# A change to a kernel

A Trainium2 kernel in raw Bass. Each change is traced through the code before it is run; then its result is given, and at the end why.

## The inputs

From the reference program:

~~~python
D_MODEL = 1024
BATCH = 1
SEQ = 512
DEPTH = 1
HEAD_DIM = 64
SB_WIDTH = D_MODEL // 2
N_HEADS_SB = SB_WIDTH // HEAD_DIM
DSA_WIDTH = D_MODEL // 2
N_HEADS_DSA = DSA_WIDTH // HEAD_DIM
KV_DIM = HEAD_DIM
IDX_HEADS = 8
IDX_DIM = 64
INDEX_TOPK_MAX = 256
BLOCK_Q = 128
REL_BUCKETS = 32
REL_MAX_DIST = 128
N_EXPERTS = 16
N_GROUPS = 4
EXPERTS_PER_GROUP = N_EXPERTS // N_GROUPS
TOP_K = 2
D_EXPERT = D_MODEL // 2
N_MOD = 6
EPS = 1e-6
IN_SIZES = [SB_WIDTH, SB_WIDTH, SB_WIDTH,
            DSA_WIDTH, KV_DIM, KV_DIM,
            IDX_HEADS * IDX_DIM, IDX_DIM, IDX_HEADS,
            D_MODEL, D_MODEL]
N_IN = int(sum(IN_SIZES))
IN_OFFSETS = [int(o) for o in np.cumsum(IN_SIZES)[:-1]]
kernel_name = "hybrid_stickbreak_dsa_grouped_moe_adaln"
_drawn_inputs = setup_inputs
def setup_inputs(seed: int = 0) -> dict:
    key = jax.random.key(seed)
    ks = jax.random.split(key, 20)
    f32 = jnp.float32
    nrm = lambda k, shape, s: jax.random.normal(k, shape, f32) * s
    return {
        "x": nrm(ks[0], (BATCH, SEQ, D_MODEL), 1.0),
        "c": nrm(ks[1], (BATCH, D_MODEL), 1.0),
        "w_ada": nrm(ks[2], (DEPTH, D_MODEL, N_MOD * D_MODEL), 0.5 * D_MODEL ** -0.5),
        "b_ada": nrm(ks[3], (DEPTH, N_MOD * D_MODEL), 0.02),
        "norm1_g": 1.0 + nrm(ks[4], (DEPTH, D_MODEL), 0.02),
        "w_in": nrm(ks[5], (DEPTH, D_MODEL, N_IN), D_MODEL ** -0.5),
        "q_norm_g": 1.0 + nrm(ks[6], (DEPTH, HEAD_DIM), 0.02),
        "k_norm_g": 1.0 + nrm(ks[7], (DEPTH, KV_DIM), 0.02),
        "rel_bias": nrm(ks[8], (REL_BUCKETS, N_HEADS_DSA), 0.5),
        "w_o_a": nrm(ks[9], (DEPTH, SB_WIDTH, D_MODEL), SB_WIDTH ** -0.5),
        "w_o_b": nrm(ks[10], (DEPTH, DSA_WIDTH, D_MODEL), DSA_WIDTH ** -0.5),
        "w_out": nrm(ks[11], (DEPTH, D_MODEL, D_MODEL), D_MODEL ** -0.5),
        "norm2_g": 1.0 + nrm(ks[12], (DEPTH, D_MODEL), 0.02),
        "router_w": nrm(ks[13], (D_MODEL, N_EXPERTS), D_MODEL ** -0.5),
        "router_b": nrm(ks[14], (N_EXPERTS,), 0.01),
        "w_gate": nrm(ks[15], (DEPTH, N_EXPERTS, D_MODEL, D_EXPERT), D_MODEL ** -0.5),
        "w_up": nrm(ks[16], (DEPTH, N_EXPERTS, D_MODEL, D_EXPERT), D_MODEL ** -0.5),
        "w_down": nrm(ks[17], (DEPTH, N_EXPERTS, D_EXPERT, D_MODEL), D_EXPERT ** -0.5),
    }
def setup_inputs(seed=0):
    import zlib
    import numpy as np
    out = dict(_drawn_inputs(seed))
    spreads = {}
    factors = {'norm1_g': 5.329,
     'q_norm_g': 8.0,
     'k_norm_g': 8.0,
     'rel_bias': 3.441,
     'norm2_g': 3.106,
     'router_b': 3.045}
    for name, (base, spread) in spreads.items():
        noise = np.random.default_rng([zlib.crc32(name.encode()), seed]).standard_normal(out[name].shape)
        drawn = base * np.exp(spread * noise) if base else spread * noise
        out[name] = __import__('jax').numpy.asarray(drawn.astype(out[name].dtype))
    for name, factor in factors.items():
        out[name] = (out[name] * factor).astype(out[name].dtype)
    return out
~~~

## The kernel

This version passes the check below. Parts that the changes do not touch are left out, as marked.

~~~python
from contextlib import ExitStack
import numpy as np
import concourse.bass as bass
from concourse import mybir
F32 = mybir.dt.float32
F32R = mybir.dt.float32r
BF16 = mybir.dt.bfloat16
I32 = mybir.dt.int32
ALU = mybir.AluOpType
ACT = mybir.ActivationFunctionType
AX = mybir.AxisListType
P = 128
D = 1024
S = 512
KD = D // P
NT = S // P
DH = 64
HEADS = 8
HW = HEADS * DH
TOPK = min(256, S // 4)
N_EXP = 16
GROUPS = 4
EPG = N_EXP // GROUPS
F_EXP = D // 2
EPS = 1e-6
BUCKETS = 32
BUCKET_DIST = 128
BIAS_LEN = 640
SCALE = DH ** -0.5
BIG_NEG = -1.0e30
FUTURE = -3.0e38
TAKEN = -2.0e38
PASSES = S // P
C_QA, C_KA, C_VA, C_QB = 0, HW, 2 * HW, 3 * HW
C_KVB = 4 * HW
C_QI = C_KVB + 2 * DH
C_KI = C_QI + HW
C_WI = C_KI + DH
C_GA = C_WI + HEADS
C_GB = C_GA + D
RAW = 4
SPL = 3
CH = 2048
EC = 6
def bucket_onehot():
    dist = np.maximum(S - 1 - np.arange(BIAS_LEN), 0)
    exact = BUCKETS // 2
    f = np.maximum(dist, 1).astype(np.float32)
    large = exact + (np.log(f / np.float32(exact)) / np.float32(np.log(BUCKET_DIST / exact))
                     * np.float32(BUCKETS - exact)).astype(np.int32)
    b = np.where(dist < exact, dist, np.minimum(large, BUCKETS - 1))
    return (np.arange(BUCKETS)[:, None] == b[None, :]).astype(np.float32)
def hybrid_layer(nc, x, c, w_ada, b_ada, norm1_g, w_in, q_norm_g, k_norm_g, rel_bias, w_o_a, w_o_b,
                 w_out, norm2_g, router_w, router_b, w_gate, w_up, w_down, onehot, out):
    mod_d = nc.dram_tensor("mod_scratch", [2, 1, 2 * D], F32, kind="Internal").ap()
    bias_d = nc.dram_tensor("bias_scratch", [HEADS, BIAS_LEN], F32, kind="Internal").ap()
    toep_d = nc.dram_tensor("toeplitz_scratch", [P, HEADS, S], F32, kind="Internal").ap()
    BASE = 16640
    def at(name, shape, dt, kb):
        assert BASE + kb * 1024 + int(np.prod(shape[1:])) * (2 if dt == BF16 else 4) <= 229368
        return nc.alloc_sbuf_tensor_at(name, [P] + shape, dt, offset=BASE + int(kb * 1024))
    raw = [at(f"raw{i}", [CH], F32, 8 * i) for i in range(RAW)]
    w_hi = [at(f"w_hi{i}", [CH], F32R, 32 + 16 * i) for i in range(SPL)]
    w_lo = [at(f"w_lo{i}", [CH], F32R, 40 + 16 * i) for i in range(SPL)]
# ... lines 65 to 113 left out
    NG = NT * GROUPS
# ... lines 115 to 121 left out
    yacc = at("yacc", [NT, D], F32, 128)
    hgT_hi = [at(f"hgT_hi{i}", [KD, P], F32R, 144 + 4 * i) for i in range(2)]
    hgT_lo = [at(f"hgT_lo{i}", [KD, P], F32R, 152 + 4 * i) for i in range(2)]
    ye_hi = at("ye_hi", [D], F32R, 160)
    ye_lo = at("ye_lo", [D], F32R, 164)
    sel = [at(f"sel{i}", [NT, P], F32R, 168 + 2 * i) for i in range(2)]
    silu = at("silu", [F_EXP], F32, 172)
    selT = [at(f"selT{i}", [NT, P], F32R, 174 + 2 * i) for i in range(2)]
    hid = at("hid", [F_EXP], F32, 178)
    hidT_hi = at("hidT_hi", [4, P], F32R, 180)
    hidT_lo = at("hidT_lo", [4, P], F32R, 182)
    gate2 = at("gate2", [D], F32, 186)
    posm = at("posm", [NT, N_EXP], F32, 200)
    comb = at("comb", [NT, N_EXP], F32, 200.5)
    cw = [at(f"cw{i}", [NT], F32, 201 + i / 8) for i in range(2)]
    small = [202.0]
    def tiny(name, shape, dt=F32):
        kb = small[0]
        n = int(np.prod(shape)) * (2 if dt == BF16 else 4)
        small[0] = kb + (n + 31) // 32 * 32 / 1024
        return at(name, shape, dt, kb)
    ident = tiny("ident", [P])
# ... lines 144 to 146 left out
    before = tiny("before", [P])
# ... lines 148 to 162 left out
    over_f = tiny("over_f", [1])
    over = tiny("over", [1], I32)
    with ExitStack() as ctx:
        ps = [ctx.enter_context(nc.psum_tensor(f"ps{i}", [P, 512], F32)) for i in range(8)]
        def sem(name):
            return ctx.enter_context(nc.semaphore(name))
        wk = w_in[0].rearrange("(c k p) n -> c p k n", k=4, p=P)
        def cols(buf, n0, n1, nk=4):
            return buf[:, :].rearrange("p (k n) -> p k n", k=nk)[:, :, n0:n1]
        chunks = []
        def add_w(name, pieces, nk=4):
            chunks.append((name, nk, pieces))
        def add_in(name, col):
            for h in range(2):
                add_w(name, [(0, 512, wk[h][:, :, col:col + 512])])
# ... lines 178 to 208 left out
        N_RAW = len(chunks)
# ... lines 210 to 217 left out
        N_W = len(w_of)
        slot_count, fill = [0] * RAW, []
# ... lines 220 to 222 left out
        raw_in = [sem(f"raw_in{i}") for i in range(RAW)]
        chunk_split = sem("chunk_split")
        hi_ready = sem("hi_ready")
        w_used = sem("w_used")
# ... lines 227 to 238 left out
        seg_ready = sem("seg_ready")
# ... lines 240 to 254 left out
        h2T_ps, h2T_sb, r_ps, r_exp, r_sel, pos_ps, route_ok = (
            sem(n) for n in ("h2T_ps", "h2T_sb", "router_ps", "router_exp", "route_sel", "pos_ps", "route_ok"))
        r_lg = sem("router_logits")
        sel_ready, cw_ready, hg_ps, hg_hi, hg_sp, g_ps, u_ps, silu_ok, hid_ok, hidT_ps, hidT_h, hidT_sp = (
            sem(n) for n in ("sel_ready", "cw_ready", "hg_ps", "hg_hi", "hg_split", "gate_ps", "up_ps", "silu_ok", "hid_ok",
                             "hidT_ps", "hidT_hi", "hidT_split"))
        y_ps, y_hi, y_sp, selT_ps, selT_sb, sc_ps, yadd = (
            sem(n) for n in ("y_ps", "y_hi", "y_split", "selT_ps", "selT_sb", "scatter_ps", "yadd"))
        posm_ok = sem("posm_ok")
        out_sb = sem("out_sb")
        SEGS = [("ada0", 0, None), ("qa", 0, True), ("ka", 1, True), ("va", 0, False), ("qi", 1, True),
                ("ada1", 0, None), ("misc", 1, None), ("qb", 0, False), ("ada2", 1, None)]
        for half in range(2):
# ... lines 268 to 270 left out
        def seg_done(name, m):
            return 4 * seg_at[name] + m + 1
        def half_before(name):
            half = SEGS[seg_at[name]][1]
            return 4 * sum(1 for _, h, _ in SEGS[:seg_at[name]] if h == half)
        def bank(name, m):
            return ps[4 * SEGS[seg_at[name]][1] + m]
        used, n_used = [], 0
# ... lines 279 to 285 left out
        N_USED = n_used
        STEPS = [(h, i) for h in range(HEADS) for i in range(NT - 1, -1, -1)]
        OFF = [sum(S - P * j for j in range(i)) for i in range(NT)]
# ... lines 289 to 294 left out
        SIDE = [t for s_ in side for t in s_]
        UNITS = [(i, h) for i in range(NT) for h in range(HEADS)]
        block = ctx.enter_context(nc.Block())
        @block.sync
        def _(sp):
            sp.dma_start(c_col[:, :], c[0].rearrange("(k p) -> p k", p=P),
                         allow_slow_non_contiguous=True).then_inc(ld_c, 16)
            def load(n):
                if n >= RAW:
                    sp.wait_ge(chunk_split, n - RAW + 1)
                name, nk, pieces = chunks[n]
                for a, b, src in pieces:
                    sp.dma_start(cols(raw[n % RAW], a, b, nk), src).then_inc(raw_in[n % RAW], 16)
            for n in range(3):
                load(n)
            sp.dma_start(xres[:, :, :], x[0].rearrange("(t p) d -> p t d", p=P)).then_inc(ld_x, 16)
            sp.dma_start(g1row[:, :], norm1_g.partition_broadcast(P).rearrange("p a d -> p (a d)")).then_inc(ld_rows, 16)
            for n in range(3, N_RAW):
                load(n)
            def expert_loads(q6, e, b):
                gv = w_gate[0].rearrange("e (c k p) f -> e c p k f", k=4, p=P)
                uv = w_up[0].rearrange("e (c k p) f -> e c p k f", k=4, p=P)
                dv = w_down[0].rearrange("e (c k p) d -> e c p k d", k=2, p=P)
                for cc in range(EC):
                    r = (EC * b + cc) % RAW
                    sp.wait_ge(chunk_split, q6 + (EC * b + cc) - RAW + 1 + N_RAW)
                    src, nk = ((gv, 4), (uv, 4), (dv, 2))[cc // 2]
                    sp.dma_start(raw[r][:, :].rearrange("p (k n) -> p k n", k=nk),
                                 src[bass.ds(e, 1), cc % 2].rearrange("a p k n -> (a p) k n")
                                 ).then_inc(raw_in[r], 16)
            with sp.Fori(0, N_EXP // 2) as q:
                for b in range(2):
                    expert_loads(q * (2 * EC), q * 2 + b, b)
            sp.wait_ge(route_ok, 1)
            more = sp.value_load(over[0:1, 0:1], min_val=0, max_val=1)
            with sp.If(more > 0):
                with sp.Fori(1, PASSES) as p:
                    with sp.Fori(0, N_EXP // 2) as q:
                        for b in range(2):
                            expert_loads(p * (N_EXP * EC) + q * (2 * EC), q * 2 + b, b)
                sp.nop()
            ov = out[0].rearrange("(t p) d -> p t d", p=P)
            for tt in range(NT):
                sp.wait_ge(out_sb, tt + 1)
                sp.dma_start(ov[:, tt], xres[:, tt]).then_inc(st_out, 16)
            sp.wait_ge(st_out, 16 * NT)
        @block.gpsimd
        def _(pool):
            n_chain = [0]
            def link(ins):
                n_chain[0] += 1
                ins.then_inc(pool_chain, 1)
                pool.wait_ge(pool_chain, n_chain[0])
            def tri(t, fill, op, base, cm, step):
                link(pool.affine_select(out=t[:, :], in_=t[:, :], compare_op=op, fill=fill, base=base,
                                        pattern=[[step, P]], channel_multiplier=cm))
# ... lines 351 to 407 left out
            pool.dma_start(gate1[:, :], mod_d[0][:, 0:D].partition_broadcast(P).rearrange("p a d -> p (a d)")).then_inc(ld_g1, 16)
            pool.wait_ge(seg_ready, seg_done("ob1", 3))
            for dst, src in ((shift2, mod_d[0][:, D:2 * D]), (amp2, mod_d[1][:, 0:D]), (g2row, norm2_g)):
                pool.dma_start(dst[:, :], src.partition_broadcast(P).rearrange("p a d -> p (a d)")).then_inc(ld_r2, 16)
            pool.wait_ge(h2T_ps, 2 * NT)
            pool.wait_ge(r_ps, 1)
            pool.dma_start(gate2[:, :], mod_d[1][:, D:2 * D].partition_broadcast(P).rearrange("p a d -> p (a d)")).then_inc(ld_g2, 16)
        @block.tensor
        def _(pe):
            def split_ready(n):
                pe.wait_ge(chunk_split, n + 1)
            def three(o, a, b, start, stop):
                pe.matmul(o, a[0], b[1], start=start, stop=False)
                pe.matmul(o, a[1], b[0], start=False, stop=False)
                return pe.matmul(o, a[0], b[0], start=False, stop=stop)
            def wpart(w, k, n0, n1):
                s_ = w % SPL
                return (w_hi[s_][:, 512 * k + n0:512 * k + n1], w_lo[s_][:, 512 * k + n0:512 * k + n1])
# ... lines 426 to 479 left out
            H = (act_hi, act_lo)
# ... lines 481 to 508 left out
            def head(t, h, c0, c1):
                o = DH * (h % 2)
                return t[o:o + DH, h // 2, c0:c1]
# ... lines 512 to 561 left out
            AVB = {u + 2: (UNITS[u][0], UNITS[u][1] // 4) for u in range(len(UNITS)) if UNITS[u][1] % 4 == 3}
# ... lines 563 to 642 left out
            def gather(X, b, half):
                if half == 0:
                    pe.wait_ge(sel_ready, X + 1)
                if not isinstance(X, int) or X >= 1:
                    pe.wait_ge(hg_sp, 2 * X + half - 1)
                for k in range(4):
                    for tt in range(NT):
                        for n, part in enumerate((h2_hi, h2_lo)):
                            kk = 4 * half + k
                            last = pe.matmul(ps[2 + half][:, P * k:P * k + P], part[:, tt, P * kk:P * kk + P],
                                             sel[b][:, tt, :], start=(tt == 0 and n == 0), stop=(tt == NT - 1 and n == 1))
                last.then_inc(hg_ps, 1)
            def turn_sel(X, b):
                if not isinstance(X, int) or X >= 1:
                    pe.wait_ge(selT_sb, X)
                for tt in range(NT):
                    last = pe.transpose(ps[7][:, P * tt:P * tt + P], sel[b][:, tt, :].bitcast(F32), ident[:, :])
                last.then_inc(selT_ps, 1)
            def scatter(X, b, ks):
                for k in ks:
                    tt, n = k // 2, k % 2
                    if k == 0:
                        pe.wait_ge(selT_sb, X + 1)
                        pe.wait_ge(y_sp, 2 * X + 2)
                    if k >= 2:
                        pe.wait_ge(yadd, 8 * X + k - 1)
                    o = ps[5 + k % 2][:, :]
                    pe.matmul(o, selT[b][:, tt, :], ye_lo[:, 512 * n:512 * n + 512], start=True, stop=False)
                    pe.matmul(o, selT[b][:, tt, :], ye_hi[:, 512 * n:512 * n + 512], start=False, stop=True
                              ).then_inc(sc_ps, 1)
            def expert(X, b, first_, last_):
                fresh = isinstance(X, int) and X == 0
                for cc in range(4):
                    pe.wait_ge(chunk_split, EC * X + cc + 1 + N_RAW)
                    s_ = (N_W + EC * b + cc) % SPL
                    if cc == 0:
                        pe.wait_ge(hg_sp, 2 * X + 2)
                        if not fresh:
                            pe.wait_ge(silu_ok, X)
                    if cc == 2 and not fresh:
                        pe.wait_ge(hid_ok, X)
                    for k in range(4):
                        kk = 4 * (cc % 2) + k
                        m = three(ps[cc // 2][:, :], (hgT_hi[b][:, kk, :], hgT_lo[b][:, kk, :]),
                                  (w_hi[s_][:, 512 * k:512 * k + 512], w_lo[s_][:, 512 * k:512 * k + 512]),
                                  kk == 0, kk == KD - 1)
                    m.then_inc((w_used, g_ps, w_used, u_ps)[cc], 1)
                    if not first_ and cc > 0:
                        scatter(X - 1, 1 - b, ((0, 1, 2), (3, 4, 5), (6, 7))[cc - 1])
                if not last_:
                    gather(X + 1, 1 - b, 0)
                pe.wait_ge(hid_ok, X + 1)
                if not fresh:
                    pe.wait_ge(hidT_sp, X)
                for f in range(4):
                    t = pe.transpose(ps[4][:, P * f:P * f + P], hid[:, P * f:P * f + P], ident[:, :])
                t.then_inc(hidT_ps, 1)
                if not last_:
                    gather(X + 1, 1 - b, 1)
                    turn_sel(X + 1, 1 - b)
                pe.wait_ge(hidT_sp, X + 1)
                if not fresh:
                    pe.wait_ge(yadd, 8 * X)
                for cc in range(4, 6):
                    pe.wait_ge(chunk_split, EC * X + cc + 1 + N_RAW)
                    s_ = (N_W + EC * b + cc) % SPL
                    for n in range(2):
                        for k in range(2):
                            f = 2 * (cc - 4) + k
                            a = D * k + 512 * n
                            m = three(ps[5 + n][:, :], (hidT_hi[:, f, :], hidT_lo[:, f, :]),
                                      (w_hi[s_][:, a:a + 512], w_lo[s_][:, a:a + 512]), f == 0, f == 3)
                    m.then_inc((w_used, y_ps)[cc - 4], 1)
            def expert_pass(X0):
                gather(X0, 0, 0)
                gather(X0, 0, 1)
                turn_sel(X0, 0)
                expert(X0, 0, True, False)
                expert(X0 + 1, 1, False, False)
                with pe.Fori(1, N_EXP // 2 - 1) as q:
                    expert(X0 + q * 2, 0, False, False)
                    expert(X0 + q * 2 + 1, 1, False, False)
                expert(X0 + N_EXP - 2, 0, False, False)
                expert(X0 + N_EXP - 1, 1, False, True)
                scatter(X0 + N_EXP - 1, 1, range(8))
            expert_pass(0)
            pe.wait_ge(route_ok, 1)
            more = pe.value_load(over[0:1, 0:1], min_val=0, max_val=1)
            with pe.If(more > 0):
                with pe.Fori(1, PASSES) as p:
                    pe.wait_ge(yadd, p * (8 * N_EXP))
                    expert_pass(p * N_EXP)
                pe.nop()
        @block.scalar
        def _(act):
            n_chain = [0]
            def link(ins):
                n_chain[0] += 1
                ins.then_inc(act_chain, 1)
                act.wait_ge(act_chain, n_chain[0])
# ... lines 743 to 943 left out
                               accum_out=rsum[:, tt:tt + 1]).then_inc(r_exp, 1)
            def high_e(X, cc, b):
                z_ = EC * b + cc
                s_ = (N_W + z_) % SPL
                act.wait_ge(raw_in[z_ % RAW], raw_value(X, z_))
                if cc >= 3:
                    act.wait_ge(*((w_used, N_USED + 3 * X + 1), (g_ps, X + 1), (w_used, N_USED + 3 * X + 2))[cc - 3])
                elif not isinstance(X, int) or X >= 1:
                    act.wait_ge(*((u_ps, X), (w_used, N_USED + 3 * X), (y_ps, X))[cc])
                elif used[N_W + cc - SPL][0] == "seg":
                    act.wait_ge(seg_ready, used[N_W + cc - SPL][1])
                else:
                    act.wait_ge(w_used, used[N_W + cc - SPL][1])
                act.activation(w_hi[s_][:, :], raw[z_ % RAW][:, :], ACT.Copy).then_inc(hi_ready, 1)
            def raw_value(X, z_):
                b = z_ // EC
                return slot_count[z_ % RAW] + 24 * (X - b) + 16 * (z_ // RAW + 1)
            def y_high(X):
                act.wait_ge(y_ps, X + 1)
                if not isinstance(X, int) or X >= 1:
                    act.wait_ge(sc_ps, 8 * X)
                for n in range(2):
                    act.activation(ye_hi[:, 512 * n:512 * n + 512], ps[5 + n][:, :], ACT.Copy).then_inc(y_hi, 1)
            def hg_high(X, b, half):
                act.wait_ge(hg_ps, 2 * X + half + 1)
                act.activation(hgT_hi[b][:, 4 * half:4 * half + 4, :],
                               ps[2 + half][:, :].rearrange("p (k s) -> p k s", k=4), ACT.Copy).then_inc(hg_hi, 1)
            def selT_copy(X, b):
                act.wait_ge(selT_ps, X + 1)
                if not isinstance(X, int) or X >= 2:
                    act.wait_ge(sc_ps, 8 * (X - 1))
                act.activation(selT[b][:, :, :], ps[7][:, :].rearrange("p (t s) -> p t s", t=NT), ACT.Copy
                               ).then_inc(selT_sb, 1)
            def expert(X, b, first_, last_):
                if not first_:
                    y_high(X - 1)
                high_e(X, 2, b)
                high_e(X, 3, b)
                act.wait_ge(g_ps, X + 1)
                if not isinstance(X, int) or X >= 1:
                    act.wait_ge(hid_ok, X)
                act.activation(silu[:, :], ps[0][:, :], ACT.Silu).then_inc(silu_ok, 1)
                high_e(X, 4, b)
                high_e(X, 5, b)
                if not last_:
                    hg_high(X + 1, 1 - b, 0)
                act.wait_ge(hidT_ps, X + 1)
                if not isinstance(X, int) or X >= 1:
                    act.wait_ge(y_ps, X)
                act.activation(hidT_hi[:, :, :], ps[4][:, :].rearrange("p (k s) -> p k s", k=4), ACT.Copy
                               ).then_inc(hidT_h, 1)
                if not last_:
                    hg_high(X + 1, 1 - b, 1)
                    selT_copy(X + 1, 1 - b)
                    high_e(X + 1, 0, 1 - b)
                    high_e(X + 1, 1, 1 - b)
            def expert_pass(X0):
                high_e(X0, 0, 0)
                high_e(X0, 1, 0)
                hg_high(X0, 0, 0)
                hg_high(X0, 0, 1)
                selT_copy(X0, 0)
                expert(X0, 0, True, False)
                expert(X0 + 1, 1, False, False)
                with act.Fori(1, N_EXP // 2 - 1) as q:
                    expert(X0 + q * 2, 0, False, False)
                    expert(X0 + q * 2 + 1, 1, False, False)
                expert(X0 + N_EXP - 2, 0, False, False)
                expert(X0 + N_EXP - 1, 1, False, True)
                y_high(X0 + N_EXP - 1)
            expert_pass(0)
            act.wait_ge(route_ok, 1)
            more = act.value_load(over[0:1, 0:1], min_val=0, max_val=1)
# ... lines 1017 to 1021 left out
        def _(dve):
            n_chain = [0]
            def link(ins):
                n_chain[0] += 1
                ins.then_inc(dve_chain, 1)
                dve.wait_ge(dve_chain, n_chain[0])
# ... lines 1028 to 1296 left out
            def pick(X, e, b):
                if not isinstance(X, int) or X >= 2:
                    dve.wait_ge(selT_ps, X - 1)
                    dve.wait_ge(hg_ps, 2 * (X - 1))
                dve.tensor_tensor(sel[b][:, :, :], iota[:, :].unsqueeze(1).broadcast_to([P, NT, P]),
                                  posm[:, :, bass.ds(e, 1)].broadcast_to([P, NT, P]), ALU.is_equal).then_inc(sel_ready, 1)
            def pick_weight(X, e, b):
                if not isinstance(X, int) or X >= 2:
                    dve.wait_ge(yadd, 8 * (X - 1))
                dve.tensor_copy(cw[b][:, :].unsqueeze(2), comb[:, :, bass.ds(e, 1)]).then_inc(cw_ready, 1)
                dve.wait_ge(cw_ready, X + 1)
            def low_e(X, cc, b):
                z_ = EC * b + cc
                s_ = (N_W + z_) % SPL
                dve.wait_ge(hi_ready, N_W + EC * X + cc + 1)
                dve.tensor_tensor(w_lo[s_][:, :], raw[z_ % RAW][:, :], w_hi[s_][:, :].bitcast(F32), ALU.subtract
                                  ).then_inc(chunk_split, 1)
            def y_low(X):
                for n in range(2):
                    dve.wait_ge(y_hi, 2 * X + n + 1)
                    dve.tensor_tensor(ye_lo[:, 512 * n:512 * n + 512], ps[5 + n][:, :],
                                      ye_hi[:, 512 * n:512 * n + 512].bitcast(F32), ALU.subtract).then_inc(y_sp, 1)
            def hg_low(X, b, half):
                dve.wait_ge(hg_hi, 2 * X + half + 1)
                hi = hgT_hi[b][:, 4 * half:4 * half + 4, :]
                dve.tensor_tensor(hgT_lo[b][:, 4 * half:4 * half + 4, :],
                                  ps[2 + half][:, :].rearrange("p (k s) -> p k s", k=4), hi.bitcast(F32), ALU.subtract
                                  ).then_inc(hg_sp, 1)
            def adds(X, b, ks):
                for k in ks:
                    tt, n = k // 2, k % 2
                    dve.wait_ge(sc_ps, 8 * X + k + 1)
                    ya = yacc[:, tt, 512 * n:512 * n + 512]
                    dve.scalar_tensor_tensor(out=ya, in0=ps[5 + k % 2][:, :], scalar=cw[b][:, tt:tt + 1], in1=ya,
                                             op0=ALU.mult, op1=ALU.add).then_inc(yadd, 1)
            def expert(X, e, b, first_, last_):
                if not first_:
                    y_low(X - 1)
                if not last_:
                    pick(X + 1, e + 1, 1 - b)
                low_e(X, 2, b)
                low_e(X, 3, b)
                if not first_:
                    adds(X - 1, 1 - b, (0, 1, 2))
                low_e(X, 4, b)
                if not first_:
                    adds(X - 1, 1 - b, (3, 4, 5))
                low_e(X, 5, b)
                if not first_:
                    adds(X - 1, 1 - b, (6, 7))
                if not last_:
                    pick_weight(X + 1, e + 1, 1 - b)
                dve.wait_ge(silu_ok, X + 1)
                dve.wait_ge(u_ps, X + 1)
                if not isinstance(X, int) or X >= 1:
                    dve.wait_ge(hidT_ps, X)
                dve.tensor_tensor(hid[:, :], ps[1][:, :], silu[:, :], ALU.mult).then_inc(hid_ok, 1)
                if not last_:
                    hg_low(X + 1, 1 - b, 0)
                dve.wait_ge(hidT_h, X + 1)
                dve.tensor_tensor(hidT_lo[:, :, :], ps[4][:, :].rearrange("p (k s) -> p k s", k=4),
                                  hidT_hi[:, :, :].bitcast(F32), ALU.subtract).then_inc(hidT_sp, 1)
                if not last_:
                    hg_low(X + 1, 1 - b, 1)
                    low_e(X + 1, 0, 1 - b)
                    low_e(X + 1, 1, 1 - b)
            def expert_pass(X0):
                pick(X0, 0, 0)
                pick_weight(X0, 0, 0)
                low_e(X0, 0, 0)
                low_e(X0, 1, 0)
                hg_low(X0, 0, 0)
                hg_low(X0, 0, 1)
                expert(X0, 0, 0, True, False)
                expert(X0 + 1, 1, 1, False, False)
                with dve.Fori(1, N_EXP // 2 - 1) as q:
                    expert(X0 + q * 2, q * 2, 0, False, False)
                    expert(X0 + q * 2 + 1, q * 2 + 1, 1, False, False)
                expert(X0 + N_EXP - 2, N_EXP - 2, 0, False, False)
                expert(X0 + N_EXP - 1, N_EXP - 1, 1, False, True)
                y_low(X0 + N_EXP - 1)
                adds(X0 + N_EXP - 1, 1, range(8))
            expert_pass(0)
            dve.wait_ge(yadd, 8 * N_EXP)
            more = dve.value_load(over[0:1, 0:1], min_val=0, max_val=1)
            with dve.If(more > 0):
                with dve.Fori(1, PASSES) as p:
                    dve.wait_ge(selT_ps, p * N_EXP)
                    dve.tensor_scalar(posm[:, :, :], posm[:, :, :], float(-P), None, ALU.add).then_inc(posm_ok, 1)
                    dve.wait_ge(posm_ok, p)
                    expert_pass(p * N_EXP)
                    dve.wait_ge(yadd, (p + 1) * (8 * N_EXP))
                dve.nop()
            dve.wait_ge(ld_g2, 16)
            for tt in range(NT):
                link(dve.tensor_tensor(yacc[:, tt, :], yacc[:, tt, :], gate2[:, :], ALU.mult))
                dve.tensor_tensor(xres[:, tt, :], xres[:, tt, :], yacc[:, tt, :], ALU.add).then_inc(out_sb, 1)
_INS = ["x", "c", "w_ada", "b_ada", "norm1_g", "w_in", "q_norm_g", "k_norm_g", "rel_bias", "w_o_a", "w_o_b", "w_out",
        "norm2_g", "router_w", "router_b", "w_gate", "w_up", "w_down"]
def kernel(**inputs):
# ... lines 1397 to 1401 left out
    args = [nc.dram_tensor(n, a.shape, mybir.dt.from_np(a.dtype), kind="ExternalInput").ap() for n, a in arrays.items()]
    out = nc.dram_tensor("out", (1, S, D), F32, kind="ExternalOutput").ap()
# ... lines 1404 to 1407 left out
~~~

## The check

Each version is built for the chip and then run in the instruction-level simulator with its race detector on. The run must end, and the outputs must be finite and agree with the reference within bounds. A version can fail by a data race, a semaphore race, a deadlock, NaN or inf, wrong values, a read of memory that it has not written, or a refusal by the build. The simulator fills memory that was never written with NaN and refuses most reads of bytes that still belong to an earlier tile.

## Change 1, to the kernel above

~~~diff
--- before.py
+++ after.py
@@ -42,6 +42,8 @@
 SPL = 3
 CH = 2048
 EC = 6
+E_RAW = 3
+E_SPL = 4
 def bucket_onehot():
     dist = np.maximum(S - 1 - np.arange(BIAS_LEN), 0)
     exact = BUCKETS // 2
@@ -122,8 +124,8 @@
     yacc = at("yacc", [NT, D], F32, 128)
     hgT_hi = [at(f"hgT_hi{i}", [KD, P], F32R, 144 + 4 * i) for i in range(2)]
     hgT_lo = [at(f"hgT_lo{i}", [KD, P], F32R, 152 + 4 * i) for i in range(2)]
-    ye_hi = at("ye_hi", [D], F32R, 160)
-    ye_lo = at("ye_lo", [D], F32R, 164)
+    ye_hi = [at("ye_hi0", [D], F32R, 160), at("ye_hi1", [D], F32R, 186)]
+    ye_lo = [at("ye_lo0", [D], F32R, 164), at("ye_lo1", [D], F32R, 190)]
     sel = [at(f"sel{i}", [NT, P], F32R, 168 + 2 * i) for i in range(2)]
     silu = at("silu", [F_EXP], F32, 172)
     selT = [at(f"selT{i}", [NT, P], F32R, 174 + 2 * i) for i in range(2)]
@@ -131,9 +133,11 @@
     hidT_hi = at("hidT_hi", [4, P], F32R, 180)
     hidT_lo = at("hidT_lo", [4, P], F32R, 182)
     gate2 = at("gate2", [D], F32, 186)
-    posm = at("posm", [NT, N_EXP], F32, 200)
-    comb = at("comb", [NT, N_EXP], F32, 200.5)
-    cw = [at(f"cw{i}", [NT], F32, 201 + i / 8) for i in range(2)]
+    posm = at("posm", [NT, N_EXP], F32, 184)
+    comb = at("comb", [NT, N_EXP], F32, 184.5)
+    slot_w = [at(f"slot_w{i}", [1], F32, 185 + i / 8) for i in range(2)]
+    e_hi = w_hi + [at("w_hi3", [CH], F32R, 24)]
+    e_lo = w_lo + [at("w_lo3", [CH], F32R, 194)]
     small = [202.0]
     def tiny(name, shape, dt=F32):
         kb = small[0]
@@ -255,12 +259,13 @@
         h2T_ps, h2T_sb, r_ps, r_exp, r_sel, pos_ps, route_ok = (
             sem(n) for n in ("h2T_ps", "h2T_sb", "router_ps", "router_exp", "route_sel", "pos_ps", "route_ok"))
         r_lg = sem("router_logits")
-        sel_ready, cw_ready, hg_ps, hg_hi, hg_sp, g_ps, u_ps, silu_ok, hid_ok, hidT_ps, hidT_h, hidT_sp = (
-            sem(n) for n in ("sel_ready", "cw_ready", "hg_ps", "hg_hi", "hg_split", "gate_ps", "up_ps", "silu_ok", "hid_ok",
+        sel_ready, hg_ps, hg_hi, hg_sp, g_ps, u_ps, silu_ok, hid_ok, hidT_ps, hidT_h, hidT_sp = (
+            sem(n) for n in ("sel_ready", "hg_ps", "hg_hi", "hg_split", "gate_ps", "up_ps", "silu_ok", "hid_ok",
                              "hidT_ps", "hidT_hi", "hidT_split"))
         y_ps, y_hi, y_sp, selT_ps, selT_sb, sc_ps, yadd = (
             sem(n) for n in ("y_ps", "y_hi", "y_split", "selT_ps", "selT_sb", "scatter_ps", "yadd"))
         posm_ok = sem("posm_ok")
+        ws_ps, ws_sb, moe_over = sem("slot_weight_ps"), sem("slot_weight_sb"), sem("moe_over")
         out_sb = sem("out_sb")
         SEGS = [("ada0", 0, None), ("qa", 0, True), ("ka", 1, True), ("va", 0, False), ("qi", 1, True),
                 ("ada1", 0, None), ("misc", 1, None), ("qb", 0, False), ("ada2", 1, None)]
@@ -316,8 +321,8 @@
                 uv = w_up[0].rearrange("e (c k p) f -> e c p k f", k=4, p=P)
                 dv = w_down[0].rearrange("e (c k p) d -> e c p k d", k=2, p=P)
                 for cc in range(EC):
-                    r = (EC * b + cc) % RAW
-                    sp.wait_ge(chunk_split, q6 + (EC * b + cc) - RAW + 1 + N_RAW)
+                    r = (EC * b + cc) % E_RAW
+                    sp.wait_ge(chunk_split, q6 + (EC * b + cc) - E_RAW + 1 + N_RAW)
                     src, nk = ((gv, 4), (uv, 4), (dv, 2))[cc // 2]
                     sp.dma_start(raw[r][:, :].rearrange("p (k n) -> p k n", k=nk),
                                  src[bass.ds(e, 1), cc % 2].rearrange("a p k n -> (a p) k n")
@@ -409,8 +414,7 @@
             pool.wait_ge(seg_ready, seg_done("ob1", 3))
             for dst, src in ((shift2, mod_d[0][:, D:2 * D]), (amp2, mod_d[1][:, 0:D]), (g2row, norm2_g)):
                 pool.dma_start(dst[:, :], src.partition_broadcast(P).rearrange("p a d -> p (a d)")).then_inc(ld_r2, 16)
-            pool.wait_ge(h2T_ps, 2 * NT)
-            pool.wait_ge(r_ps, 1)
+            pool.wait_ge(moe_over, 1)
             pool.dma_start(gate2[:, :], mod_d[1][:, D:2 * D].partition_broadcast(P).rearrange("p a d -> p (a d)")).then_inc(ld_g2, 16)
         @block.tensor
         def _(pe):
@@ -653,28 +657,36 @@
                                              sel[b][:, tt, :], start=(tt == 0 and n == 0), stop=(tt == NT - 1 and n == 1))
                 last.then_inc(hg_ps, 1)
             def turn_sel(X, b):
+                pe.wait_ge(ws_sb, X + 1)
+                for tt in range(NT):
+                    last = pe.transpose(ps[7][:, P * tt:P * tt + P], sel[b][:, tt, :].bitcast(F32), ident[:, :])
+                last.then_inc(selT_ps, 1)
+            def slot_weight(X, e, b):
                 if not isinstance(X, int) or X >= 1:
                     pe.wait_ge(selT_sb, X)
                 for tt in range(NT):
-                    last = pe.transpose(ps[7][:, P * tt:P * tt + P], sel[b][:, tt, :].bitcast(F32), ident[:, :])
-                last.then_inc(selT_ps, 1)
-            def scatter(X, b, ks):
+                    last = pe.matmul(ps[7][:, 0:1], sel[b][:, tt, :].bitcast(F32), comb[:, tt, bass.ds(e, 1)],
+                                     start=(tt == 0), stop=(tt == NT - 1))
+                last.then_inc(ws_ps, 1)
+            def scatter(X, ks):
                 for k in ks:
                     tt, n = k // 2, k % 2
                     if k == 0:
-                        pe.wait_ge(selT_sb, X + 1)
-                        pe.wait_ge(y_sp, 2 * X + 2)
+                        pe.wait_ge(selT_sb, X + 2)
+                        pe.wait_ge(y_sp, 2 * X + 4)
                     if k >= 2:
-                        pe.wait_ge(yadd, 8 * X + k - 1)
+                        pe.wait_ge(yadd, 4 * X + k - 1)
                     o = ps[5 + k % 2][:, :]
-                    pe.matmul(o, selT[b][:, tt, :], ye_lo[:, 512 * n:512 * n + 512], start=True, stop=False)
-                    pe.matmul(o, selT[b][:, tt, :], ye_hi[:, 512 * n:512 * n + 512], start=False, stop=True
-                              ).then_inc(sc_ps, 1)
-            def expert(X, b, first_, last_):
+                    for b in range(2):
+                        pe.matmul(o, selT[b][:, tt, :], ye_lo[b][:, 512 * n:512 * n + 512], start=(b == 0), stop=False)
+                        last = pe.matmul(o, selT[b][:, tt, :], ye_hi[b][:, 512 * n:512 * n + 512], start=False,
+                                         stop=(b == 1))
+                    last.then_inc(sc_ps, 1)
+            def expert(X, e, b, first_, last_):
                 fresh = isinstance(X, int) and X == 0
                 for cc in range(4):
                     pe.wait_ge(chunk_split, EC * X + cc + 1 + N_RAW)
-                    s_ = (N_W + EC * b + cc) % SPL
+                    s_ = (EC * b + cc) % E_SPL
                     if cc == 0:
                         pe.wait_ge(hg_sp, 2 * X + 2)
                         if not fresh:
@@ -684,11 +696,11 @@
                     for k in range(4):
                         kk = 4 * (cc % 2) + k
                         m = three(ps[cc // 2][:, :], (hgT_hi[b][:, kk, :], hgT_lo[b][:, kk, :]),
-                                  (w_hi[s_][:, 512 * k:512 * k + 512], w_lo[s_][:, 512 * k:512 * k + 512]),
+                                  (e_hi[s_][:, 512 * k:512 * k + 512], e_lo[s_][:, 512 * k:512 * k + 512]),
                                   kk == 0, kk == KD - 1)
                     m.then_inc((w_used, g_ps, w_used, u_ps)[cc], 1)
-                    if not first_ and cc > 0:
-                        scatter(X - 1, 1 - b, ((0, 1, 2), (3, 4, 5), (6, 7))[cc - 1])
+                    if not first_ and b == 0 and cc > 0:
+                        scatter(X - 2, ((0, 1, 2), (3, 4, 5), (6, 7))[cc - 1])
                 if not last_:
                     gather(X + 1, 1 - b, 0)
                 pe.wait_ge(hid_ok, X + 1)
@@ -698,39 +710,43 @@
                     t = pe.transpose(ps[4][:, P * f:P * f + P], hid[:, P * f:P * f + P], ident[:, :])
                 t.then_inc(hidT_ps, 1)
                 if not last_:
+                    slot_weight(X + 1, e + 1, 1 - b)
                     gather(X + 1, 1 - b, 1)
                     turn_sel(X + 1, 1 - b)
                 pe.wait_ge(hidT_sp, X + 1)
-                if not fresh:
-                    pe.wait_ge(yadd, 8 * X)
+                if b == 1:
+                    pe.wait_ge(y_sp, 2 * X)
+                elif not fresh:
+                    pe.wait_ge(yadd, 4 * X)
                 for cc in range(4, 6):
                     pe.wait_ge(chunk_split, EC * X + cc + 1 + N_RAW)
-                    s_ = (N_W + EC * b + cc) % SPL
+                    s_ = (EC * b + cc) % E_SPL
                     for n in range(2):
                         for k in range(2):
                             f = 2 * (cc - 4) + k
                             a = D * k + 512 * n
                             m = three(ps[5 + n][:, :], (hidT_hi[:, f, :], hidT_lo[:, f, :]),
-                                      (w_hi[s_][:, a:a + 512], w_lo[s_][:, a:a + 512]), f == 0, f == 3)
+                                      (e_hi[s_][:, a:a + 512], e_lo[s_][:, a:a + 512]), f == 0, f == 3)
                     m.then_inc((w_used, y_ps)[cc - 4], 1)
             def expert_pass(X0):
                 gather(X0, 0, 0)
+                slot_weight(X0, 0, 0)
                 gather(X0, 0, 1)
                 turn_sel(X0, 0)
-                expert(X0, 0, True, False)
-                expert(X0 + 1, 1, False, False)
+                expert(X0, 0, 0, True, False)
+                expert(X0 + 1, 1, 1, False, False)
                 with pe.Fori(1, N_EXP // 2 - 1) as q:
-                    expert(X0 + q * 2, 0, False, False)
-                    expert(X0 + q * 2 + 1, 1, False, False)
-                expert(X0 + N_EXP - 2, 0, False, False)
-                expert(X0 + N_EXP - 1, 1, False, True)
-                scatter(X0 + N_EXP - 1, 1, range(8))
+                    expert(X0 + q * 2, q * 2, 0, False, False)
+                    expert(X0 + q * 2 + 1, q * 2 + 1, 1, False, False)
+                expert(X0 + N_EXP - 2, N_EXP - 2, 0, False, False)
+                expert(X0 + N_EXP - 1, N_EXP - 1, 1, False, True)
+                scatter(X0 + N_EXP - 2, range(8))
             expert_pass(0)
             pe.wait_ge(route_ok, 1)
             more = pe.value_load(over[0:1, 0:1], min_val=0, max_val=1)
             with pe.If(more > 0):
                 with pe.Fori(1, PASSES) as p:
-                    pe.wait_ge(yadd, p * (8 * N_EXP))
+                    pe.wait_ge(yadd, p * (4 * N_EXP))
                     expert_pass(p * N_EXP)
                 pe.nop()
         @block.scalar
@@ -944,26 +960,24 @@
                                accum_out=rsum[:, tt:tt + 1]).then_inc(r_exp, 1)
             def high_e(X, cc, b):
                 z_ = EC * b + cc
-                s_ = (N_W + z_) % SPL
-                act.wait_ge(raw_in[z_ % RAW], raw_value(X, z_))
-                if cc >= 3:
-                    act.wait_ge(*((w_used, N_USED + 3 * X + 1), (g_ps, X + 1), (w_used, N_USED + 3 * X + 2))[cc - 3])
+                s_ = z_ % E_SPL
+                act.wait_ge(raw_in[z_ % E_RAW], slot_count[z_ % E_RAW] + 32 * (X - b) + 16 * (z_ // E_RAW + 1))
+                if cc >= 4:
+                    act.wait_ge(*((w_used, N_USED + 3 * X + 1), (g_ps, X + 1))[cc - 4])
                 elif not isinstance(X, int) or X >= 1:
-                    act.wait_ge(*((u_ps, X), (w_used, N_USED + 3 * X), (y_ps, X))[cc])
-                elif used[N_W + cc - SPL][0] == "seg":
-                    act.wait_ge(seg_ready, used[N_W + cc - SPL][1])
+                    act.wait_ge(*((w_used, N_USED + 3 * X - 1), (u_ps, X), (w_used, N_USED + 3 * X), (y_ps, X))[cc])
+                elif cc < SPL:
+                    kind, value = used[max(w for w in range(N_W) if w % SPL == cc)]
+                    act.wait_ge(seg_ready if kind == "seg" else w_used, value)
                 else:
-                    act.wait_ge(w_used, used[N_W + cc - SPL][1])
-                act.activation(w_hi[s_][:, :], raw[z_ % RAW][:, :], ACT.Copy).then_inc(hi_ready, 1)
-            def raw_value(X, z_):
-                b = z_ // EC
-                return slot_count[z_ % RAW] + 24 * (X - b) + 16 * (z_ // RAW + 1)
-            def y_high(X):
+                    act.wait_ge(chunk_split, N_RAW)
+                act.activation(e_hi[s_][:, :], raw[z_ % E_RAW][:, :], ACT.Copy).then_inc(hi_ready, 1)
+            def y_high(X, b):
                 act.wait_ge(y_ps, X + 1)
-                if not isinstance(X, int) or X >= 1:
-                    act.wait_ge(sc_ps, 8 * X)
+                if not isinstance(X, int) or X >= 2:
+                    act.wait_ge(sc_ps, 4 * (X - b))
                 for n in range(2):
-                    act.activation(ye_hi[:, 512 * n:512 * n + 512], ps[5 + n][:, :], ACT.Copy).then_inc(y_hi, 1)
+                    act.activation(ye_hi[b][:, 512 * n:512 * n + 512], ps[5 + n][:, :], ACT.Copy).then_inc(y_hi, 1)
             def hg_high(X, b, half):
                 act.wait_ge(hg_ps, 2 * X + half + 1)
                 act.activation(hgT_hi[b][:, 4 * half:4 * half + 4, :],
@@ -971,21 +985,26 @@
             def selT_copy(X, b):
                 act.wait_ge(selT_ps, X + 1)
                 if not isinstance(X, int) or X >= 2:
-                    act.wait_ge(sc_ps, 8 * (X - 1))
+                    act.wait_ge(sc_ps, 4 * (X - b))
                 act.activation(selT[b][:, :, :], ps[7][:, :].rearrange("p (t s) -> p t s", t=NT), ACT.Copy
                                ).then_inc(selT_sb, 1)
+            def weight_copy(X, b):
+                act.wait_ge(ws_ps, X + 1)
+                if not isinstance(X, int) or X >= 2:
+                    act.wait_ge(hid_ok, X - 1)
+                act.activation(slot_w[b][:, :], ps[7][:, 0:1], ACT.Copy).then_inc(ws_sb, 1)
             def expert(X, b, first_, last_):
                 if not first_:
-                    y_high(X - 1)
-                high_e(X, 2, b)
+                    y_high(X - 1, 1 - b)
                 high_e(X, 3, b)
+                high_e(X, 4, b)
                 act.wait_ge(g_ps, X + 1)
                 if not isinstance(X, int) or X >= 1:
                     act.wait_ge(hid_ok, X)
                 act.activation(silu[:, :], ps[0][:, :], ACT.Silu).then_inc(silu_ok, 1)
-                high_e(X, 4, b)
                 high_e(X, 5, b)
                 if not last_:
+                    high_e(X + 1, 0, 1 - b)
                     hg_high(X + 1, 1 - b, 0)
                 act.wait_ge(hidT_ps, X + 1)
                 if not isinstance(X, int) or X >= 1:
@@ -993,14 +1012,16 @@
                 act.activation(hidT_hi[:, :, :], ps[4][:, :].rearrange("p (k s) -> p k s", k=4), ACT.Copy
                                ).then_inc(hidT_h, 1)
                 if not last_:
+                    weight_copy(X + 1, 1 - b)
+                    high_e(X + 1, 1, 1 - b)
                     hg_high(X + 1, 1 - b, 1)
                     selT_copy(X + 1, 1 - b)
-                    high_e(X + 1, 0, 1 - b)
-                    high_e(X + 1, 1, 1 - b)
+                    high_e(X + 1, 2, 1 - b)
             def expert_pass(X0):
-                high_e(X0, 0, 0)
-                high_e(X0, 1, 0)
+                for cc in range(3):
+                    high_e(X0, cc, 0)
                 hg_high(X0, 0, 0)
+                weight_copy(X0, 0)
                 hg_high(X0, 0, 1)
                 selT_copy(X0, 0)
                 expert(X0, 0, True, False)
@@ -1010,7 +1031,7 @@
                     expert(X0 + q * 2 + 1, 1, False, False)
                 expert(X0 + N_EXP - 2, 0, False, False)
                 expert(X0 + N_EXP - 1, 1, False, True)
-                y_high(X0 + N_EXP - 1)
+                y_high(X0 + N_EXP - 1, 1)
             expert_pass(0)
             act.wait_ge(route_ok, 1)
             more = act.value_load(over[0:1, 0:1], min_val=0, max_val=1)
@@ -1300,71 +1321,65 @@
                     dve.wait_ge(hg_ps, 2 * (X - 1))
                 dve.tensor_tensor(sel[b][:, :, :], iota[:, :].unsqueeze(1).broadcast_to([P, NT, P]),
                                   posm[:, :, bass.ds(e, 1)].broadcast_to([P, NT, P]), ALU.is_equal).then_inc(sel_ready, 1)
-            def pick_weight(X, e, b):
-                if not isinstance(X, int) or X >= 2:
-                    dve.wait_ge(yadd, 8 * (X - 1))
-                dve.tensor_copy(cw[b][:, :].unsqueeze(2), comb[:, :, bass.ds(e, 1)]).then_inc(cw_ready, 1)
-                dve.wait_ge(cw_ready, X + 1)
             def low_e(X, cc, b):
                 z_ = EC * b + cc
-                s_ = (N_W + z_) % SPL
+                s_ = z_ % E_SPL
                 dve.wait_ge(hi_ready, N_W + EC * X + cc + 1)
-                dve.tensor_tensor(w_lo[s_][:, :], raw[z_ % RAW][:, :], w_hi[s_][:, :].bitcast(F32), ALU.subtract
+                dve.tensor_tensor(e_lo[s_][:, :], raw[z_ % E_RAW][:, :], e_hi[s_][:, :].bitcast(F32), ALU.subtract
                                   ).then_inc(chunk_split, 1)
-            def y_low(X):
+            def y_low(X, b):
                 for n in range(2):
                     dve.wait_ge(y_hi, 2 * X + n + 1)
-                    dve.tensor_tensor(ye_lo[:, 512 * n:512 * n + 512], ps[5 + n][:, :],
-                                      ye_hi[:, 512 * n:512 * n + 512].bitcast(F32), ALU.subtract).then_inc(y_sp, 1)
+                    dve.tensor_tensor(ye_lo[b][:, 512 * n:512 * n + 512], ps[5 + n][:, :],
+                                      ye_hi[b][:, 512 * n:512 * n + 512].bitcast(F32), ALU.subtract).then_inc(y_sp, 1)
             def hg_low(X, b, half):
                 dve.wait_ge(hg_hi, 2 * X + half + 1)
                 hi = hgT_hi[b][:, 4 * half:4 * half + 4, :]
                 dve.tensor_tensor(hgT_lo[b][:, 4 * half:4 * half + 4, :],
                                   ps[2 + half][:, :].rearrange("p (k s) -> p k s", k=4), hi.bitcast(F32), ALU.subtract
                                   ).then_inc(hg_sp, 1)
-            def adds(X, b, ks):
+            def adds(X, ks):
                 for k in ks:
                     tt, n = k // 2, k % 2
-                    dve.wait_ge(sc_ps, 8 * X + k + 1)
+                    dve.wait_ge(sc_ps, 4 * X + k + 1)
                     ya = yacc[:, tt, 512 * n:512 * n + 512]
-                    dve.scalar_tensor_tensor(out=ya, in0=ps[5 + k % 2][:, :], scalar=cw[b][:, tt:tt + 1], in1=ya,
-                                             op0=ALU.mult, op1=ALU.add).then_inc(yadd, 1)
+                    dve.tensor_tensor(ya, ps[5 + k % 2][:, :], ya, ALU.add).then_inc(yadd, 1)
             def expert(X, e, b, first_, last_):
                 if not first_:
-                    y_low(X - 1)
+                    y_low(X - 1, 1 - b)
                 if not last_:
                     pick(X + 1, e + 1, 1 - b)
-                low_e(X, 2, b)
+                spread = not first_ and b == 0
                 low_e(X, 3, b)
-                if not first_:
-                    adds(X - 1, 1 - b, (0, 1, 2))
+                if spread:
+                    adds(X - 2, (0, 1, 2))
                 low_e(X, 4, b)
-                if not first_:
-                    adds(X - 1, 1 - b, (3, 4, 5))
+                if spread:
+                    adds(X - 2, (3, 4, 5))
                 low_e(X, 5, b)
-                if not first_:
-                    adds(X - 1, 1 - b, (6, 7))
-                if not last_:
-                    pick_weight(X + 1, e + 1, 1 - b)
+                if spread:
+                    adds(X - 2, (6, 7))
                 dve.wait_ge(silu_ok, X + 1)
                 dve.wait_ge(u_ps, X + 1)
+                dve.wait_ge(ws_sb, X + 1)
                 if not isinstance(X, int) or X >= 1:
                     dve.wait_ge(hidT_ps, X)
-                dve.tensor_tensor(hid[:, :], ps[1][:, :], silu[:, :], ALU.mult).then_inc(hid_ok, 1)
+                dve.scalar_tensor_tensor(out=hid[:, :], in0=silu[:, :], scalar=slot_w[b][:, 0:1], in1=ps[1][:, :],
+                                         op0=ALU.mult, op1=ALU.mult).then_inc(hid_ok, 1)
                 if not last_:
+                    low_e(X + 1, 0, 1 - b)
                     hg_low(X + 1, 1 - b, 0)
                 dve.wait_ge(hidT_h, X + 1)
                 dve.tensor_tensor(hidT_lo[:, :, :], ps[4][:, :].rearrange("p (k s) -> p k s", k=4),
                                   hidT_hi[:, :, :].bitcast(F32), ALU.subtract).then_inc(hidT_sp, 1)
                 if not last_:
+                    low_e(X + 1, 1, 1 - b)
                     hg_low(X + 1, 1 - b, 1)
-                    low_e(X + 1, 0, 1 - b)
-                    low_e(X + 1, 1, 1 - b)
+                    low_e(X + 1, 2, 1 - b)
             def expert_pass(X0):
                 pick(X0, 0, 0)
-                pick_weight(X0, 0, 0)
-                low_e(X0, 0, 0)
-                low_e(X0, 1, 0)
+                for cc in range(3):
+                    low_e(X0, cc, 0)
                 hg_low(X0, 0, 0)
                 hg_low(X0, 0, 1)
                 expert(X0, 0, 0, True, False)
@@ -1374,10 +1389,10 @@
                     expert(X0 + q * 2 + 1, q * 2 + 1, 1, False, False)
                 expert(X0 + N_EXP - 2, N_EXP - 2, 0, False, False)
                 expert(X0 + N_EXP - 1, N_EXP - 1, 1, False, True)
-                y_low(X0 + N_EXP - 1)
-                adds(X0 + N_EXP - 1, 1, range(8))
+                y_low(X0 + N_EXP - 1, 1)
+                adds(X0 + N_EXP - 2, range(8))
             expert_pass(0)
-            dve.wait_ge(yadd, 8 * N_EXP)
+            dve.wait_ge(yadd, 4 * N_EXP)
             more = dve.value_load(over[0:1, 0:1], min_val=0, max_val=1)
             with dve.If(more > 0):
                 with dve.Fori(1, PASSES) as p:
@@ -1385,8 +1400,10 @@
                     dve.tensor_scalar(posm[:, :, :], posm[:, :, :], float(-P), None, ALU.add).then_inc(posm_ok, 1)
                     dve.wait_ge(posm_ok, p)
                     expert_pass(p * N_EXP)
-                    dve.wait_ge(yadd, (p + 1) * (8 * N_EXP))
+                    dve.wait_ge(yadd, (p + 1) * (4 * N_EXP))
                 dve.nop()
+            link(dve.memset(over_f[:, :], 0.0))
+            dve.memset(over_f[:, :], 0.0).then_inc(moe_over, 1)
             dve.wait_ge(ld_g2, 16)
             for tt in range(NT):
                 link(dve.tensor_tensor(yacc[:, tt, :], yacc[:, tt, :], gate2[:, :], ALU.mult))
~~~

### Trace

1. The hunks in order.
 - Constants: `E_RAW = 3`, `E_SPL = 4`.
 - SBUF: `ye_hi`/`ye_lo` become pairs (160/164 and 186/190 KiB). `posm` and `comb` go to 184 and 184.5, `slot_w` to 185. `w_hi3` sits on raw3 at 24 KiB and `w_lo3` at 194.
 - Semaphores: `cw_ready` goes; `ws_ps`, `ws_sb`, `moe_over` come.
 - SP: expert loads rotate over 3 raw slots.
 - Pool: the `gate2` load waits on `moe_over`.
 - PE: `slot_weight` is new (ps[7] column 0). `turn_sel` waits on `ws_sb`. `scatter` takes two experts at a time, in even experts. The y matmuls have new waits.
 - ACT: `high_e` slots and waits, `y_high`, `selT_copy`, `weight_copy` and a new order of calls.
 - DVE: `pick_weight` goes, `adds` is a plain add, `hid` takes the slot weight, and `yadd` counts are halved.
 - Tail: two memsets of `over_f`, the second incrementing `moe_over`.

2. Space. `w_lo3` holds 2048 fp32, 8 KiB, so it covers 194 to 202, and `small` starts at 202. `ye_hi1` covers 186 to 190 and `ye_lo1` 190 to 194. `hidT_lo` is 2 KiB and ends at 184; `posm` and `comb` take 256 bytes each. No printed MoE buffers collide except `gate2` with `ye_hi1`, whose load now follows `moe_over`. Earlier tenants of 184 to 202 lie in left-out lines and stay undecided.

3. Raw slots. Does z=0 overwrite an unsplit raw0? It waits for `chunk_split` N_RAW-2, z=1 for N_RAW-1, z=2 for N_RAW. The old wait for z=0 was N_RAW-3, which covers chunk N_RAW-4 only, so raw0's last chunk would be N_RAW-4, and the new thresholds are each one higher. N_RAW itself is not printed. In the steady state z waits for chunk z-3, the previous user of its slot. The counts agree too: 12 loads per pair over 3 slots is 4 each, 64 per pair, which is `32 * (X - b)`.

4. Weight slots, z % 4. z=4 replaces z=0: `w_used` N_USED+3X+1, counted at cc 0. z=5 replaces z=1: `g_ps` X+1. z=6 (X odd, cc 0) replaces z=2: N_USED+3X-1 = N_USED+3(X-1)+2, counted at cc 2 of X-1. cc 1 replaces cc 3: `u_ps` X. cc 2 replaces cc 4: N_USED+3X. cc 3 replaces cc 5: `y_ps` X. Twelve per pair is divisible by 4, so this repeats. For X=0, slot 3 waits on `chunk_split` N_RAW, when all early raw chunks are released. The slots are ordered.

5. `slot_weight`: `pe.matmul(ps[7][:, 0:1], sel[b]...bitcast(F32), comb...)` has both operands fp32 in SBUF and its output in PSUM. It waits for `selT_sb` X, the last read of ps[7]; `weight_copy` waits for `ws_ps`, and `turn_sel` for `ws_sb` X+1. `sel` is covered by the `sel_ready` wait in `gather(…, 0)`, earlier on the same queue. `slot_w[b]` is rewritten after `hid_ok` X-1, the read for X-2. Column 0 and the transposes never meet.

6. `scatter(X, ks)` with X even: for k=0 it waits for `selT_sb` X+2 and `y_sp` 2X+4, so both experts of the pair must be split. It is called as `scatter(X - 2, …)` when `b == 0`, so pair (0,1) is scattered inside PE `expert(2)`, after cc 1, 2 and 3. `sc_ps` is then 8 after pair (0,1), 16 after (2,3), or 4 per expert.

7. `y_high(X, b)` waits for `sc_ps` 4(X-b). For X=2 that is 8: `ye_hi[0]` was last read by pair (0,1). For X=3 it is also 8. `y_high(2, 0)` runs in ACT `expert(3)`, after PE `expert(2)` has scattered. The wait can be met there.

8. `selT_copy(X, b)` has the same form: `act.wait_ge(sc_ps, 4 * (X - b))`. When is it called? In ACT `expert(X, …)` as `selT_copy(X + 1, 1 - b)`, one expert earlier than the matching `y_high`. Run by hand:
 - `selT_copy(0, 0)` in `expert_pass` and `selT_copy(1, 1)` in `expert(0)`: X < 2, no `sc_ps` wait.
 - `selT_copy(2, 0)` in `expert(1)`, b=1: X=2 is an int and X >= 2, so the wait is `sc_ps` >= 8.
 At that point no scatter has run: PE `expert(0)` has `first_` true and PE `expert(1)` has b=1.

9. Can PE supply the 8 while ACT stands there? PE ends `expert(1)` with `turn_sel(2, 0)` and the y matmuls, then enters `expert(2)`. cc 0 and cc 1 need chunks 0 and 1 of expert 2, and `high_e(2, 0)` and `high_e(2, 1)` precede `selT_copy` in ACT `expert(1)`. So PE may reach `scatter(0, (0, 1, 2))`. It needs `selT_sb` 2, which holds from X=0 and 1, and `y_sp` 4.

10. Who brings `y_sp` to 4? DVE `y_low(1, 1)`, which waits for `y_hi` 3 and 4. Those come from `y_high(1, 1)`, the first call of ACT `expert(2)`, which comes after `selT_copy(2, 0)` in the ACT program. ACT's instructions are issued in its own program order, and its queue is strict FIFO by the Trainium skill's PSUM page, so `y_high(1, 1)` cannot pass the wait.

11. The cycle: ACT waits in `selT_copy(2, 0)` for `sc_ps` 8; `sc_ps` needs PE `scatter(0)`; that needs `y_sp` 4; that needs `y_hi` 4; that needs ACT past the wait. Does another line increment `sc_ps`? In the printed code only `last.then_inc(sc_ps, 1)` in `scatter`, and every call follows the same `y_sp` wait for k=0. `high_e(2, 2)` also stands behind the wait, so DVE stops at `low_e(2, 2)`. No schedule avoids this.

12. Does something fail earlier? PE `expert(1)` waits for `y_sp` 2 before overwriting ps[5] and ps[6]; `y_high(0, 0)` and `y_low(0, 0)` come first in expert 1. `hid` takes `slot_w[b][:, 0:1]` as a [P, 1] scalar after `ws_sb`, with only one PSUM tensor. `pick(2)` waits for `selT_ps` 1, issued after `slot_weight(0)` on PE, where matmuls complete in order. Removing `pick_weight` takes only the waits that guarded `cw`, which nothing reads any more. `adds` and the tail are never reached with work to do.

13. Weighing: the cycle among ACT, PE and DVE at the third expert is certain and rests wholly on printed lines. The unseen earlier tenants of 184 to 202 KiB could only produce an earlier fault, for which nothing printed speaks. The forecast is a hang in the first expert pass, with ACT at `sc_ps` >= 8 and PE at `y_sp` >= 4.

Verdict before the run: it deadlocks (chance of passing: 3 in 100).

### Result

The version deadlocked.

~~~text
DeadlockException: Deadlock detected!
simulate(): machine quiescent with 23 timeline(s) still parked — deadlock:
  core 0 I-325: parked on SemWait { wait: SyncWait { sync_type: semaphore, id: 104, ant_name: Some("chunk_split"), wait_mode: sem_ge_reg, wait_value: None, wait_reg: Some("SP_tmp_322") }, receive_overhead_ns: 0 }
  core 0 I-3309: parked on SemWait { wait: SyncWait { sync_type: semaphore, id: 197, ant_name: Some("y_split"), wait_mode: sem_ge_reg, wait_value: None, wait_reg: Some("PE_tmp_3306") }, receive_overhead_ns: 29 }
  core 0 I-570: parked on SemWait { wait: SyncWait { sync_type: semaphore, id: 205, ant_name: Some("moe_over"), wait_mode: sem_ge_imm, wait_value: Some(1), wait_reg: None }, receive_overhead_ns: 8 }
  core 0 I-6467: parked on SemWait { wait: SyncWait { sync_type: semaphore, id: 200, ant_name: Some("scatter_ps"), wait_mode: sem_ge_imm, wait_value: Some(8), wait_reg: None }, receive_overhead_ns: 8 }
[cut]
~~~

## Trying a fix

Steps 8 to 11 found this: I-6467 is `selT_copy(2, 0)` on `scatter_ps` 8, and I-3309 is PE's `scatter` on `y_split`. For even X, the copy must follow PE's scatter of pair (X-2, X-1), yet precede `slot_weight(X + 1, …)`; ACT `expert(X)` before `weight_copy` provides that place.

~~~diff
--- before.py
+++ after.py
@@ -1013,8 +1013,11 @@
                                ).then_inc(hidT_h, 1)
                 if not last_:
+                    if b == 0 and not first_:
+                        selT_copy(X, 0)
                     weight_copy(X + 1, 1 - b)
                     high_e(X + 1, 1, 1 - b)
                     hg_high(X + 1, 1 - b, 1)
-                    selT_copy(X + 1, 1 - b)
+                    if b == 0:
+                        selT_copy(X + 1, 1)
                     high_e(X + 1, 2, 1 - b)
             def expert_pass(X0):
~~~

At the new place `hidT_ps` X+1 has arrived, so PE has issued the scatter and `sc_ps` 4X can be met. The transposes stay in ps[7] until `slot_weight(X + 1, …)`, which waits for `selT_sb` X+1. `scatter(X - 2, …)` needs only `selT_sb` X, and each copy still runs once per expert. Odd copies keep a wait that can be met. The remaining risk is earlier tenants of 184 to 202 KiB in left-out lines, and arithmetic the deadlock hid. Chance of passing: 84 in 100.

The patched version passed the check.

The pass confirms that the patch cures the cycle and that no second fault shows in the simulator; the patched version was not run on a chip. Pair batching, `slot_weight` and the odd copies stay. Given up is the early even copy: its transposes stay in ps[7] for longer, and `slot_weight(X + 1, …)` now waits behind that copy in the same expert. The two edits of the patch, the added even copy and the narrowed odd one, were not tested apart.

## Why change 1 failed

The rule, from the code: a wait on one engine must not stand before that engine's own increment on which the wait depends. In the older kernel `selT_copy(2, 0)` needed only expert 0's scatter, and `y_high(0)` already stood before it on ACT.

A chip would hang too: the Trainium skill's page on debugging hangs names unsatisfiable semaphore waits as a usual cause.

The trace in hindsight. The forecast of a deadlock was right. Steps 8 to 11 decided it and hold, apart from one remark in step 8. The immediate 8 fits `selT_copy(2, 0)`, since ACT's later waits for that count, `selT_copy(3, 1)`, `y_high(2, 0)` and `y_high(3, 1)`, lie inside the loop. Step 9's claim that PE gets as far as the scatter fits the parked `y_split` wait. One remark in step 8 is false: `selT_copy(X)` is called two experts before the matching `y_high(X)`, not one, as `selT_copy(2, 0)` in `expert(1)` and `y_high(2, 0)` in `expert(3)` show. The cycle does not rest on it. Step 3's N_RAW and step 2's earlier tenants of 184 to 202 KiB rested on left-out lines, as the steps say. The patched version keeps those buffer places and raw thresholds, and its pass settles both doubts for the simulator. It also bears out step 12, which found no second fault.

To carry over. When work is batched over two iterations and its semaphore count rescaled, rerun each consumer's wait at the place where it is called. See whether the producer of that count needs something that the same engine issues only later.
